# A change to a kernel

A Trainium2 kernel in raw Bass. Each change is traced through the code before it is run; then its result is given, and at the end why.

## The inputs

From the reference program:

~~~python
D_MODEL = 1024
BATCH = 1
SEQ = 256
DEPTH = 1
GRID_W = 64
CTX_LEN = 256
NH_M = 4
DQK_M = D_MODEL // 8
DV_M = D_MODEL // 4
MLSTM_CHUNK = 128
NH_D = 8
DH_D = D_MODEL // 16
Q_BLOCK = 128
ROPE_BASE = 10000.0
N_EXPERTS = 32
TOP_K = 4
D_FF = D_MODEL
SWIGLU_LIMIT = 7.0
SWIGLU_ALPHA = 1.702
EXPERT_BLOCK = 128
NORM_EPS = 1e-6
SPLIT_SIZES = (NH_M * DQK_M, NH_M * DQK_M, NH_M * DV_M, 4 * NH_M, NH_M * DV_M,
               NH_D * 2 * DH_D, NH_D * 2 * DH_D, NH_D * 2 * DH_D, D_MODEL, D_MODEL)
IN_COLS = sum(SPLIT_SIZES)
DEPTH_2 = 2
N_META = 16
BLOCK = 128
PAD = BLOCK - N_META
D_RNN = D_MODEL
LRU_BLOCKS = 8
LRU_BS = D_RNN // LRU_BLOCKS
LRU_C = 8.0
CONV_A = 4
N_Q_HEADS = 16
N_KV_HEADS = 2
HEAD_DIM = 64
Q_PER_KV = N_Q_HEADS // N_KV_HEADS
WINDOW = 128
Q_DIM = N_Q_HEADS * HEAD_DIM
KV_DIM = N_KV_HEADS * HEAD_DIM
EVEN_IN = 2 * D_RNN + Q_DIM + 2 * KV_DIM
EVEN_MIX = D_RNN + Q_DIM
D_SSM = 2 * D_MODEL
SSD_HEADDIM = 64
SSD_HEADS = D_SSM // SSD_HEADDIM
def setup_inputs(seed=0):
    out = dict(first_inputs(seed))
    for name, value in second_inputs(seed + 1).items():
        if name != "x":
            out[name + "_2"] = value
    return out
def setup_inputs(seed=0):
    import zlib
    import numpy as np
    out = dict(_drawn_inputs(seed))
    spreads = {}
    factors = {'mlstm_norm_g': 15.088,
     'diff_norm_g': 9.536,
     'router_b': 3.156,
     'exp_b1': 8.0,
     'exp_b2': 37.553,
     'l0_lru_b_a_2': 40.372,
     'l0_lru_b_x_2': 8.0,
     'l0_ffn_conv_b_2': 5.439,
     'l1_ssm_conv_b_2': 7.747,
     'l1_ffn_conv_b_2': 8.0,
     'norm2_g': 2.673}
    for name, (base, spread) in spreads.items():
        noise = np.random.default_rng([zlib.crc32(name.encode()), seed]).standard_normal(out[name].shape)
        drawn = base * np.exp(spread * noise) if base else spread * noise
        out[name] = jnp.asarray(drawn.astype(out[name].dtype))
    for name, factor in factors.items():
        out[name] = (out[name] * factor).astype(out[name].dtype)
    return out
~~~

## The kernel

This version passes the check below. Parts that the changes do not touch are left out, as marked.

~~~python
import math
from contextlib import ExitStack
import concourse.bass as bass
from concourse import mybir
import numpy as np
F32 = mybir.dt.float32
I32 = mybir.dt.int32
U32 = mybir.dt.uint32
ALU = mybir.AluOpType
ACT = mybir.ActivationFunctionType
AX_X = mybir.AxisListType.X
P = 128
D = 1024
KT = D // P
# ... lines 15 to 17 left out
NH_M, DV_M = 4, 256
NH_D, DH_D = 8, 64
LAM_INIT = 0.8 - 0.6 * math.exp(-0.3 * 0)
GRID_W, ROPE_BASE = 64, 10000.0
NE, TOPK, FF = 32, 4, 1024
LIMIT, ALPHA = 7.0, 1.702
GROUP = 32
# ... lines 25 to 77 left out
META = 16
L = META + T
# ... lines 80 to 82 left out
FT = FF2 // P
# ... lines 84 to 91 left out
R = 6
UW = 2048
NL = 2
def layout(items):
    at, out = 0, {}
# ... lines 97 to 116 left out
        at, n = CONST[name]
# ... lines 118 to 176 left out
        at, n = PARAM[name]
        out[:, at:at + n] = np.asarray(value).reshape(-1, n)
    both = np.stack([i["c"][0], i["c_ctx"]])
# ... lines 180 to 227 left out
def lay_out(i):
# ... lines 229 to 256 left out
    for n in (0, 1):
        out[f"w_up{n}"] = units(interleave(i[f"l{n}_ffn_w_up_2"]))
        out[f"w_down{n}"] = deep_units(i[f"l{n}_ffn_w_down_2"], 2)
    return {name: np.ascontiguousarray(a) for name, a in out.items()}
ARENA = 31744
LATE, LAST = META - 2, META
# ... lines 263 to 269 stand in the diff
    def __init__(self, eng, sem):
        self.eng, self.sem, self.n = eng, sem, 0
# ... lines 272 to 277 left out
        self.eng, self.sem, self.i, self.per, self.n = eng, sem, i, per, 0
# ... lines 279 to 286 left out
        self.unit = self.tile = self.out = self.norm = 0
def program(nc, dram, out):
    with ExitStack() as ctx:
# ... lines 290 to 292 left out
        def sem(name):
            if name not in sems:
                sems[name] = ctx.enter_context(nc.semaphore(name))
            return sems[name]
# ... lines 297 to 303 left out
        bank = ctx.enter_context(nc.psum_tensor("bank", [P, 8, 512], F32))
# ... lines 305 to 320 left out
        def prm(name, a=0, n=1):
            at = PARAM[name][0] + a
            return par[:, at:at + n]
# ... lines 324 to 337 left out
        tail, first_unit = [], {}
# ... lines 339 to 366 left out
        for n, unit in enumerate(order):
# ... lines 368 to 386 left out
        def tile_out(eng, at, last_in_unit):
            if last_in_unit:
                at.unit += 1
                eng.wait_ge(sem("unit_used"), at.unit)
            else:
                at.tile += 1
                eng.wait_ge(sem("tile_done"), at.tile)
            b = at.out % NL
            at.out += 1
            return bank[:, 6 + b, :], sem(f"bank_read{b}")
        def tile_skip(at, last_in_unit):
            if last_in_unit:
                at.unit += 1
            else:
                at.tile += 1
            at.out += 1
        def tile_taken(eng, at, last_in_unit):
            b, n = at.out % NL, at.out // NL + 1
            tile_skip(at, last_in_unit)
            eng.wait_ge(sem(f"bank_read{b}"), n)
        def project(pe, at, n_units, rhs, n, first=None, behind=None, a=0):
# ... lines 408 to 420 left out
        def quarters(s):
            v = ring[:, s, :].rearrange("p (q j c m) -> p c j q m", q=KT // 2, j=2, c=2)
            return v[:, 0, 0], v[:, 0, 1], v[:, 1, 0], v[:, 1, 1]
# ... lines 424 to 426 left out
        def project_seven(pe, at, n_units, a):
            h = (L - a) // 2
            b11, b21, b22 = halves(ub, 0, 0, a), halves(ub, 1, 0, a), halves(ub, 1, 1, a)
            for unit in range(n_units):
                s = slot_filled(pe, at)
                n, at.seven = at.seven, at.seven + 1
                a11, a12, a21, a22 = quarters(s)
                low, mid, high = SEVEN_BANKS[n % 2]
                if n >= 2:
                    pe.wait_ge(sem("seven_read"), n - 1)
# ... lines 437 to 441 left out
                product(low, 0, a11, b11)
# ... lines 443 to 455 stand in the diff
            for unit in range(n_units):
# ... lines 457 to 466 left out
        def project_deep(pe, at, parts, kt, rhs, n, outs=KT, first=None, done=None, a=0):
# ... lines 468 to 483 left out
        def norm_squares(act, src, dst, tiles=KT):
            for k in range(tiles):
                act.activation(dst(k), src(k), ACT.Square).then_inc(sem("squares"), 1)
        def norm_sums(pe, at, sq, n, tiles=KT):
# ... lines 488 to 492 left out
        def norm_root(act, at, dst, n, width, a=0):
# ... lines 494 to 541 left out
        cact = sb("cact", [P, 2 * KT, 16])
# ... lines 543 to 589 left out
        Place.at = 30720
# ... lines 591 to 606 left out
        most_f = take(1)
# ... lines 608 to 611 left out
        order_i = sb("order_i", [P, NE], I32)
        topi = sb("topi", [P, TT, 8], U32)
        most_i = sb("most_i", [P, 1], I32)
        Place.at = 0
# ... lines 616 to 634 left out
        Place.at = second
        up = take(2, 2, L + 2)
        cv = take(2, 2, L)
        gl = take(2, L)
        actF = take(FT, L)
        wsum = take(SUMS, 4, UW // 4)
        usum = take(4, KT // 2, L // 2, at=27136)
        Place.at = second
# ... lines 643 to 667 left out
        lru1 = sb("lru1", [P, KT])
        lru2 = sb("lru2", [P, KT])
        lru3 = sb("lru3", [P, KT])
        nlru = sb("nlru", [P, KT])
# ... lines 672 to 680 left out
        def _(sp):
            def fill(n, src, width):
                if n >= R:
                    sp.wait_ge(sem("unit_used"), n - R + 1)
                sp.dma_start(ring[:, n % R, 0:width], src).then_inc(sem(f"filled{n % R}"), 16)
            sp.dma_start(par[:, :], dram["params"]).then_inc(sem("par_loaded"), 16)
            sp.dma_start(xT, dram["xT"]).then_inc(sem("x_loaded"), 16)
            sp.dma_start(ctxT[:, :, :], dram["ctxT"]).then_inc(sem("x_loaded"), 16)
            sp.dma_start(con[:, 0:FIRST], dram["consts"][:, 0:FIRST]).then_inc(sem("ones_loaded"), 16)
            for n, (src, width) in enumerate(stream):
                fill(n, src, width)
            known = {0: 0}
            for n, (at, j) in enumerate(order):
# ... lines 694 to 700 stand in the diff
                elif s < len(spare):
                    sp.wait_ge(sem("phase"), 4 * 4)
                elif s == ES - 1:
                    sp.wait_ge(sem("merged"), 1)
                else:
                    sp.wait_ge(sem("unit_used"), MOE0 - (MOE0 - 1 - (s - len(spare))) % R)
# ... lines 707 to 713 stand in the diff
                sp.nop().then_inc(sem("more_used"), R)
                with sp.Fori(0, MORE) as b:
                    with sp.Fori(0, NE) as r:
                        e = sp.value_load(order_i[0:1, bass.ds(r, 1)], min_val=0, max_val=NE - 1)
                        for j in range(EU):
                            sp.wait_ge(sem("more_used"), (b * NE + r) * EU + (j + 1))
                            name, c = ("w_e1", j) if j < KT else ("w_e2", j - KT)
                            sp.dma_start(ring[:, j % R, :], dram[name][bass.ds(e, 1), c, :, :].rearrange("a p n -> (a p) n"))\
                              .then_inc(sem(f"expert_filled{j % R}"), 16)
                sp.wait_ge(sem("more_used"), R + MORE * NE * EU)
            with sp.Else():
                sp.nop()
            for j in range(R):
                name, count = last_use[len(spare) + (TAIL0 + j) % R]
                sp.wait_ge(sem(name), count)
                fill(TAIL0 + j, *tail[j])
            for n, (src, width) in enumerate(tail):
                if n >= R:
                    fill(TAIL0 + n, src, width)
            for k in range(0, KT, 2):
                sp.wait_ge(sem("h_ready"), 4 * KT + k + 2)
                sp.dma_start(out[:, k:k + 2, :], xT[:, k:k + 2, :]).then_inc(sem("stored"), 16)
            sp.wait_ge(sem("stored"), 16 * KT // 2)
        @block.scalar
        def _(act):
# ... lines 739 to 745 stand in the diff
                act.activation(sq.rearrange("p a (b c) -> p (a b) c", c=512)[:, k, T:2 * T], ctxT[:, k, :],
                               ACT.Square).then_inc(sem("squares"), 1)
# ... lines 748 to 750 left out
            act.activation(ada[:, 0, :], bank[:, 6, :], ACT.Copy).then_inc(sem("ada_copied"), 1)
            at.unit = KT
            for j in range(2):
                for k in range(KT):
                    act.wait_ge(sem("u_scaled"), KT * j + k + 1)
                    act.activation(u[:, k, j * T:(j + 1) * T], u[:, k, j * T:(j + 1) * T], ACT.Identity,
                                   bias=mod[:, k, j:j + 1]).then_inc(sem("u_ready"), 1)
            def copy_tiles(n_units, dst, width, func=ACT.Copy):
                for n in range(2 * n_units):
                    o, free = tile_out(act, at, n % 2 == 1)
                    act.activation(dst(n), o[:, 0:width], func).then_inc(free, 1)
            def copy_tokens(n_units, dst):
                for n in range(n_units):
                    for t in range(4):
                        o, free = tile_out(act, at, t == 3)
                        act.activation(dst[:, t, n * 256:(n + 1) * 256], o[:, 0:256], ACT.Copy).then_inc(free, 1)
# ... lines 767 to 770 left out
            act.activation(gt1[:, :, :], gt1[:, :, :], ACT.Exp, scale=-1.0).then_inc(sem("gate_step"), 1)
# ... lines 772 to 790 left out
            def gate_copy(n):
                free = tile_out(act, at, n % 2 == 1)[1]
# ... lines 793 to 805 left out
                       .then_inc(sem("ada_copied"), 1)
# ... lines 807 to 809 left out
            act.activation(ada[:, 1, :], bank[:, 6, :], ACT.Copy).then_inc(sem("ada_copied"), 1)
# ... lines 811 to 814 left out
            act.activation(rs8[:, 0:4, :], bank[:, 0:2, :].rearrange("p a (b c) -> p (a b) c", c=T), ACT.Sqrt,
                           bias=cst("eps"), scale=1.0 / DV_M).then_inc(sem("head_root"), 1)
# ... lines 817 to 825 left out
            for h in range(NH_D):
                if h >= 2:
                    act.wait_ge(sem("a_turned"), 2 * (h - 1))
                for j in range(4):
                    act.wait_ge(sem("negmax"), 4 * h + j + 1)
                    act.activation(PA[:, h % 2, j, :], bank[:, j, :], ACT.Exp, bias=nm[:, h % 2, j:j + 1],
                                   scale=DH_D ** -0.5, accum_out=den[:, h % 2, j:j + 1]).then_inc(sem("probs"), 1)
# ... lines 833 to 845 left out
            act.activation(rs8[:, :, :], bank[:, 0:4, :].rearrange("p a (b c) -> p (a b) c", c=T), ACT.Sqrt,
                           bias=cst("eps"), scale=1.0 / (2 * DH_D)).then_inc(sem("head_root"), 1)
# ... lines 848 to 850 left out
            act.wait_ge(sem("bank_read0"), at.out // NL)
# ... lines 852 to 879 left out
            for i, (ka, kb) in enumerate(LEAD_PARTS):
                act.wait_ge(sem("gathered"), i + 1)
                for k in range(ka, kb):
                    ins = act.activation(xe[:, 0, k, 0:LEAD], bank[:, i, (k - ka) * LEAD:(k - ka + 1) * LEAD], ACT.Identity,
                                         bias=mod[:, 24 + k, 0:1])
# ... lines 885 to 915 left out
            def sigmoid(g):
# ... lines 917 to 919 left out
                act.activation(sgm[:, g % 2, :], hg[:, g % 2, :], ACT.Sigmoid, scale=ALPHA).then_inc(sem("sig_ready"), 1)
# ... lines 921 to 928 left out
            for n in range(NI + 2):
                before = ITEMS[n - 1][1] if 1 <= n <= NI else []
                quad, chunk = quad_due(n), chunk_due(n)
                if n == 1:
                    act.wait_ge(sem("bias_step"), 1)
# ... lines 934 to 940 stand in the diff
                if before:
# ... lines 942 to 957 left out
            with act.If(most > 0):
                more_barrier(act, 1)
                with act.Fori(0, MORE) as b:
                    with act.Fori(0, NE) as r:
# ... lines 962 to 970 left out
                        act.wait_ge(sem("more_used"), i * EU + (R + KT))
                        for g in range(2):
                            act.activation(ht[:, g, :], bank[:, 4 + g, :], ACT.Copy).then_inc(sem("ht_ready"), 1)
                        for g in range(2):
                            act.wait_ge(sem("h_biased"), i * 2 + (GROUPS + g + 1))
                            act.activation(sgm[:, g, :], hg[:, g, :], ACT.Sigmoid, scale=ALPHA).then_inc(sem("sig_ready"), 1)
                        act.wait_ge(sem("more_used"), i * EU + (R + EU))
# ... lines 978 to 988 left out
            def first_tiles():
                for k in range(KT):
                    act.wait_ge(sem("x2_ready"), k + 1)
                    act.activation(ym[:, k, META:], xT[:, k, :], ACT.Copy, scale=fin_g[:, k:k + 1]).then_inc(sem("ug_ready"), 1)
                    act.activation(sqb[:, k, META:], xT[:, k, :], ACT.Square, scale=fin_w[:, k:k + 1]).then_inc(sem("squares"), 1)
# ... lines 994 to 1001 left out
                act.activation(rs2, bank[:, 4, 0:T], ACT.Sqrt, bias=cst("eps"), scale=1.0 / D).then_inc(sem("norm_root"), 1)
            def pre_tiles(g, a=0):
                for k in range(KT):
                    act.wait_ge(sem("h_ready"), at.h + k + 1)
                    act.activation(ym[:, k, a:], hT[:, k, a:], ACT.Copy, scale=prm(g, k)).then_inc(sem("ug_ready"), 1)
# ... lines 1007 to 1009 left out
            def result_tiles(parts, g, a=0):
                sqrt_table()
                for k in range(KT):
                    for _ in range(parts - 1):
                        at.unit += 1
                    o, free = tile_out(act, at, True)
                    act.activation(sqb[:, k, a:], o[:, a:L], ACT.Square).then_inc(sem("squares"), 1)
                    act.activation(ym[:, k, a:], o[:, a:L], ACT.Copy, scale=prm(g, k)).then_inc(free, 1)
                norm_root(act, at, rsb[:, a:], L, D, a)
            at.seven = 0
            def seven_first(b, a):
                h = (L - a) // 2
                low = SEVEN_BANKS[at.seven % 2][0]
                at.seven += 1
                at.unit += 1
                act.wait_ge(sem("unit_used"), at.unit)
                act.activation(up[:, b, 0, 2 + a:].rearrange("p (l t) -> p l t", l=2),
# ... lines 1027 to 1043 stand in the diff
                at.ffn += FT
            def ffn_gelu(j, a):
                act.wait_ge(sem("ffn_conv"), at.ffn + j + 1)
                act.activation(gl[:, j % 2, a:], cv[:, j % 2, 0, a:], ACT.Gelu_apprx_tanh).then_inc(sem("ffn_gelu"), 1)
            at.ffn = 0
# ... lines 1049 to 1055 stand in the diff
                act.activation(rg[:, n, :], bank[:, b, 0:L], ACT.Sigmoid, bias=prm("lru_ba", n))
                act.activation(ig[:, n, :], bank[:, b + 1, 0:L], ACT.Sigmoid, bias=prm("lru_bx", n))\
                   .then_inc(sem("lru_gate_read"), 1)
            for n in range(8):
                if n < 2:
                    tile_skip(at, n % 2 == 1)
                else:
                    o, free = tile_out(act, at, n % 2 == 1)
                    act.activation(xr[:, n, 3:], o[:, 0:L], ACT.Copy).then_inc(free, 1)
                if n >= 3:
                    lru_sigmoids(n - 3)
            def gate_tile(n):
                o, free = tile_out(act, at, n % 2 == 1)
                act.activation(ga[:, n, :], o[:, 0:L], ACT.Copy).then_inc(free, 1)
            for n in range(3):
# ... lines 1071 to 1077 stand in the diff
            act.wait_ge(sem("lru_tanh"), 8)
            for n in range(8):
                act.activation(rg[:, n, :], rg[:, n, :], ACT.Exp, scale=nlru[:, n:n + 1]).then_inc(sem("lru_decay"), 1)
            for n in range(4, 8):
                gate_tile(n)
            act.wait_ge(sem("bank_read0"), at.out // 2)
# ... lines 1084 to 1086 left out
            o, free = tile_out(act, at, False)
            act.activation(k0[:, :], o[:, 0:L], ACT.Copy).then_inc(free, 1)
            act.wait_ge(sem("lru_ratio"), 8)
            act.activation(th[:, :, :], th[:, :, :], ACT.Sqrt, scale=2.0).then_inc(sem("lru_root"), 1)
            o, free = tile_out(act, at, True)
            act.activation(v0[:, 0:2, :], o[:, 0:2 * P].rearrange("p (a b) -> p a b", a=2), ACT.Copy)
            act.activation(v0[0:META, 2, :], o[0:META, 2 * P:3 * P], ACT.Copy).then_inc(free, 1)
            def swa_exp(i):
                act.wait_ge(sem("swa_negmax"), i + 1)
                b = i % 4
                for t, (a, z) in enumerate(swa_spans(i)):
                    act.activation(sc[:, b, a:z], sc[:, b, a:z], ACT.Exp, bias=snm[:, b, t:t + 1],
                                   scale=HD ** -0.5, accum_out=sden[:, b, t:t + 1])
                n = len(swa_spans(i))
                act.activation(ssk[:, b, 0:n], snm[:, b, 0:n], ACT.Exp, bias=prm("sinks", i)).then_inc(sem("swa_exp"), 1)
# ... lines 1102 to 1118 left out
            for j in range(10):
# ... lines 1120 to 1122 left out
                if j < 8:
                    o, free = tile_out(act, at, j % 2 == 1)
# ... lines 1125 to 1144 left out
            for n in range(2, ST):
                o, free = tile_out(act, at, n % 2 == 1)
# ... lines 1147 to 1160 left out
            for n in range(CT):
                o, free = tile_out(act, at, n % 2 == 1)
# ... lines 1163 to 1194 left out
        def _(dve):
# ... lines 1196 to 1199 left out
            def modulation(g, b):
# ... lines 1201 to 1203 left out
                bias = prm("ada_b", 16 * g, 16).rearrange("p (q c) -> p q c", q=4)
# ... lines 1205 to 1269 left out
            def divide(i):
# ... lines 1271 to 1274 left out
                for j in range(2):
                    dst = aout[:, 2 * h + j, :] if d == 0 else tmp[:, j, :]
# ... lines 1277 to 1345 left out
            for p in range(4):
                for branch in range(2):
                    for c in range(2):
                        n = 2 * p + c
                        dve.wait_ge(sem("gate_sig"), 2 * n + branch + 1)
                        o, free = tile_out(dve, at, c == 1)
# ... lines 1352 to 1354 left out
                        else:
                            dve.tensor_tensor(tmg, o[:, 0:T], gb[:, n, :], ALU.mult).then_inc(free, 1)
                            dve.wait_ge(free, (at.out + 1) // NL)
# ... lines 1358 to 1361 left out
            for k in range(8):
                o, free = tile_out(dve, at, k % 2 == 1)
                dve.scalar_tensor_tensor(out=xT[:, k, :], in0=o[:, 0:T], scalar=mod[:, 16 + k, 0:1], in1=xT[:, k, :],
                                         op0=ALU.mult, op1=ALU.add).then_inc(free, 1)
# ... lines 1366 to 1399 left out
            chain(dve.tensor_tensor(rank[0:2 * NE, :], rank[0:2 * NE, :], cst("half")[0:2 * NE, :], ALU.add))
# ... lines 1401 to 1407 stand in the diff
                chain(dve.tensor_tensor(pg[:, t, 0:NE], pg[:, t, 0:NE], chosen[:, t, 0:NE], ALU.mult))
                chain(dve.reduce_sum(gsum[:, t:t + 1], pg[:, t, 0:NE], AX_X))
                chain(dve.reciprocal(gsum[:, t:t + 1], gsum[:, t:t + 1]))
                dve.tensor_scalar(pg[:, t, 0:NE], pg[:, t, 0:NE], gsum[:, t:t + 1], None, ALU.mult)\
# ... lines 1412 to 1418 stand in the diff
            def select(c):
# ... lines 1420 to 1448 left out
            def bias(part, e):
                return b1P[:, part * KT:(part + 1) * KT, e:e + 1].rearrange("p (q c) o -> p c q o", c=2)\
                          .to_broadcast([P, 2, 4, GROUP])
            def activate(g, n, i):
# ... lines 1453 to 1455 left out
                biased = step(dve.tensor_tensor(four(gate), four(bank[:, 6, 0:256]), bias(0, e), ALU.add))
                linear = step(dve.tensor_tensor(four(lin), four(bank[:, 6, 256:512]), bias(1, e), ALU.add))
# ... lines 1458 to 1463 left out
                gated = step(dve.scalar_tensor_tensor(out=lin, in0=lin, scalar=1.0, in1=gate, op0=ALU.add, op1=ALU.mult))
                dve.wait_ge(sem("moe_step"), gated)
# ... lines 1466 to 1468 left out
                dst = actT[:, n % 2, :, i * GROUP:(i + 1) * GROUP] if i < 2 else third[:, :, :]
                dst = dst.rearrange("p (q c) t -> p c q t", c=2)
                dve.tensor_tensor(dst, four(lin), four(sgm[:, g % 2, :]), ALU.mult).then_inc(sem("act_ready"), 1)
            select(0)
            for n in range(NI + 2):
                before = ITEMS[n - 1][1] if 1 <= n <= NI else []
                quad, chunk = quad_due(n), chunk_due(n)
# ... lines 1476 to 1482 stand in the diff
                if before:
# ... lines 1484 to 1490 left out
            with dve.If(most > 0):
# ... lines 1492 to 1494 left out
                for t in range(TT):
                    ins = dve.tensor_tensor(gp[:, t, NE:2 * NE], gp[:, t, NE:2 * NE], over[:, :], ALU.subtract)
                ins.then_inc(sem("more_start"), 1)
                dve.wait_ge(sem("more_start"), 2)
                with dve.Fori(0, MORE) as b:
                    dve.tensor_scalar(gp[:, :, NE:2 * NE], gp[:, :, NE:2 * NE], -2.0 * GROUP, None, ALU.add).then_inc(sem("more_pass"), 1)
                    with dve.Fori(0, NE) as r:
# ... lines 1502 to 1512 left out
                        for g in range(2):
# ... lines 1514 to 1524 left out
                            dst = actT[:, 0, :, g * GROUP:(g + 1) * GROUP].rearrange("p (q c) t -> p c q t", c=2)
# ... lines 1526 to 1539 left out
            def scaled_tile(dst, last_in_unit, a):
                o, free = tile_out(dve, at, last_in_unit)
                dve.tensor_tensor(dst, o[:, a:L], rsb[:, a:], ALU.mult).then_inc(free, 1)
# ... lines 1543 to 1549 left out
            def post_norm(a=0):
                norm_inverse(dve, at, chain, rsb[:, a:])
                for k in range(KT + 1):
                    if k < KT:
                        dve.tensor_tensor(ym[:, k, a:], ym[:, k, a:], rsb[:, a:], ALU.mult).then_inc(sem("post_scaled"), 1)
                    if k > 0:
                        dve.wait_ge(sem("post_scaled"), at.post + k)
                        dve.tensor_tensor(hT[:, k - 1, a:], hT[:, k - 1, a:], ym[:, k - 1, a:], ALU.add)\
                           .then_inc(sem("h_ready"), 1)
                at.post += KT
            def conv(dst, src, w, b, taps, last, a=0):
                chain(dve.tensor_scalar(dst, src[:, a:L], w(0), b, ALU.mult, ALU.add))
                for k in range(1, taps):
                    ins = dve.scalar_tensor_tensor(out=dst, in0=src[:, a + k:k + L], scalar=w(k), in1=dst,
                                                   op0=ALU.mult, op1=ALU.add)
                    if k < taps - 1 or last is None:
                        chain(ins)
                    else:
                        ins.then_inc(last, 1)
            at.seven = 0
            def unit_halves(a):
# ... lines 1571 to 1574 left out
                chain(dve.tensor_tensor(usum[:, 0, :, 0:h], b12, b11, ALU.subtract))
                dve.tensor_tensor(usum[:, 2, :, 0:h], b22, b12, ALU.subtract)
                chain(dve.tensor_tensor(usum[:, 1, :, 0:h], b22, usum[:, 0, :, 0:h], ALU.subtract))
                dve.tensor_tensor(usum[:, 3, :, 0:h], b21, usum[:, 1, :, 0:h], ALU.subtract).then_inc(sem("halves_ready"), 1)
            at.summed = 0
            def weight_sums(unit):
                n, at.summed = at.summed, at.summed + 1
                a11, a12, a21, a22 = quarters(unit % R)
# ... lines 1583 to 1592 stand in the diff
                n, at.seven = at.seven, at.seven + 1
                low, mid, high = SEVEN_BANKS[n % 2]
                at.unit += 1
                dve.wait_ge(sem("seven_first"), at.seven)
                v = up[:, b, :, 2 + a:].rearrange("p c (l t) -> p c l t", l=2)
                start = second + 2 * b * (L + 2) + 2 + a + h
                inner = arena[:, start:start + 2 * (L + 2 - h)].rearrange("p (x t) -> p x t", x=2)[:, :, 0:h]
                def two(b, part):
                    return bank[:, b, part * h:(part + 2) * h].rearrange("p (x t) -> p x t", x=2)
                def both(b, part):
                    return bank[:, b, part * h:(part + 1) * h].unsqueeze(1).to_broadcast([P, 2, h])
                chain(dve.tensor_tensor(v[:, 0], v[:, 0], two(low, 1), ALU.add))
                chain(dve.tensor_tensor(v[:, 1, 0], v[:, 0, 1], bank[:, mid, 0:h], ALU.add))
                chain(dve.tensor_tensor(v[:, :, 1], inner, both(mid, 1), ALU.add))
# ... lines 1607 to 1637 stand in the diff
            at.unit = TAIL0
            at0 = at.out
            chain(dve.memset(xr[:, :, 0:3], 0.0))
            pre_norm(lambda c: xr[:, c, 3:])
            for n in range(8):
                if n < 2:
                    dve.wait_ge(sem(f"bank_read{(at0 + n) % NL}"), (at0 + n) // NL + 1)
                else:
                    o, free = tile_out(dve, at, n % 2 == 1)
                    dve.wait_ge(free, (at.out + 1) // NL)
# ... lines 1648 to 1659 stand in the diff
                chain(dve.tensor_scalar(mix[:, n, :], th[:, n, :], 1.0, None, ALU.add))
                chain(dve.reciprocal(mix[:, n, :], mix[:, n, :]))
# ... lines 1662 to 1748 left out
            for n in range(CT):
                o, free = tile_out(dve, at, n % 2 == 1)
# ... lines 1751 to 1813 left out
        def _(pool):
# ... lines 1815 to 1839 left out
            def add_squares(step, done, a=0):
                for k in range(1, KT - 1):
# ... lines 1842 to 1855 stand in the diff
            at = Count()
            def ada_unit(k, b):
                s = slot_filled(pe, at)
                for q in range(4):
                    mm = pe.matmul(bank[q * 32:(q + 1) * 32, b, :],
                                   cact[:, 2 * k:2 * k + 2, :],
                                   ring[:, s, q * 512:(q + 1) * 512], start=(k == 0), stop=(k == KT - 1))
                mm.then_inc(sem("unit_used"), 1)
                at.unit += 1
            def ada_turn(row, b):
# ... lines 1866 to 1872 stand in the diff
                if n == 2:
# ... lines 1874 to 1876 left out
                    mm = pe.matmul(bank[:, NB_NORM, :], ones, squares[:, k, :], start=(k == 0), stop=(k == KT - 1))
# ... lines 1878 to 1884 stand in the diff
            def u_all(k):
# ... lines 1886 to 1921 left out
            pe.wait_ge(sem("bank_read0"), at.out // 2)
# ... lines 1923 to 1927 left out
            def m_rows(i):
# ... lines 1929 to 1931 left out
                pe.matmul(bank[:, 2 + i % 2, :], cst("ident", h, 1).to_broadcast([P, P]), crow[:, d, :, :],
                          start=True, stop=True).then_inc(sem("m_rows"), 1)
            def gate_tile(n):
# ... lines 1935 to 1937 left out
                pe.wait_ge(sem(f"bank_read{last % NL}"), last // NL + 1)
# ... lines 1939 to 1946 left out
            for i in range(8):
                h = i // 2
                if i < 7:
                    m_rows(i + 1)
# ... lines 1951 to 1957 stand in the diff
                    gate_tile(i)
# ... lines 1959 to 1973 left out
            for k in range(KT):
                pe.wait_ge(sem("squares"), at.norm + k + 1)
                h = k // 2
                mm = pe.matmul(bank[:, h // 2, (h % 2) * T:(h % 2 + 1) * T], ones, sq8[:, k, :],
# ... lines 1978 to 1984 stand in the diff
            pe.matmul(bank[:, 4, 0:2], ones, lamc[:, 0:2], start=True, stop=True).then_inc(sem("lambda_step"), 1)
            arrive(pe)
# ... lines 1987 to 2154 left out
            def w2(n):
                e, groups, first, last = ITEMS[n]
                pe.wait_ge(sem("act_ready"), groups[-1] + 1)
                for j in range(4):
# ... lines 2159 to 2161 left out
                    for c in range(2):
                        k = 2 * j + c
                        for i, g in enumerate(groups):
# ... lines 2165 to 2178 left out
            for n in range(NI + 2):
                before = ITEMS[n - 1][1] if 1 <= n <= NI else []
                quad, chunk = quad_due(n), chunk_due(n)
                if n == 1:
                    pe.wait_ge(sem("bias_loaded"), 32)
# ... lines 2184 to 2190 stand in the diff
                    if n < NI:
                        w1_step(n, k)
# ... lines 2193 to 2283 left out
            with pe.Else():
                pe.nop()
# ... lines 2286 to 2296 left out
                    at.norm += KT
            def result_sum(out):
# ... lines 2299 to 2305 stand in the diff
                      .then_inc(sem("norm_sum"), 1)
                    at.norm += KT
# ... lines 2308 to 2325 left out
            def ffn(a=0, a2=0):
                pre_unit(a)
                for j in range(1, FT):
                    if j in SEVENS:
                        project_seven(pe, at, 1, a)
                    else:
                        project(pe, at, 1, lambda k: ub[:, k, a:], L, first=ub_first if j == 1 else None, a=a)
                at.ub += KT
                at.ffn += FT
                at.a = a2
                project_deep(pe, at, 2, FT // 2, lambda k: actF[:, k, a2:], L, done=result_sum, a=a2,
                             first=lambda k: pe.wait_ge(sem("ffn_act"), at.ffn - FT + k + 1))
# ... lines 2338 to 2541 left out
        chain(dve.scalar_tensor_tensor(out=q, in0=q, scalar=1.0 / n, in1=e, op0=ALU.add, op1=ALU.mult))
    chain(dve.scalar_tensor_tensor(out=q, in0=q, scalar=1.0, in1=s, op0=ALU.add, op1=ALU.mult))
# ... lines 2544 to 2556 left out
~~~

## The check

Each version is built for the chip and then run in the instruction-level simulator with its race detector on. The run must end, and the outputs must be finite and agree with the reference within bounds. A version can fail by a data race, a semaphore race, a deadlock, NaN or inf, wrong values, a read of memory that it has not written, or a refusal by the build. The simulator fills memory that was never written with NaN and refuses most reads of bytes that still belong to an earlier tile. The race detector takes semaphore waits and drains, with what follows from them, as order. Queue order serves between TensorE's matmuls and transposes, except in the row-tile case below; on another engine it does not order a compute instruction's write after an earlier compute instruction's read, whatever the distance. It also counts as data races, when nothing orders them, two engines on one PSUM bank and 32-partition quadrant, reads included; two matmuls from different row tiles of one tiling mode into one bank and quadrant; and two Pool instructions in which different Q7 cores both read or both write the same 16 partitions, the cores being counted from each operand's start partition. A wait on an engine's compute instruction covers its earlier compute instructions. Most reads of SBUF or PSUM bytes last written under another tensor's name are refused, padding included.

## Change 1, to the kernel above

~~~diff
--- before.py
+++ after.py
@@ -263,7 +263,7 @@
 LAST_PHASE = 5
 DECAYS = 6
 MERGE0 = (56, 48, 80)
-SEVENS = range(3, FT - 2, 2)
+SEVENS = range(3, FT - 1)
 SUMS = 2
 SEVEN_BANKS = ((0, 1, 2), (3, 4, 5))
 class Chain:
@@ -443,13 +443,13 @@
                 product(low, 1, a12, b21)
                 pe.wait_ge(sem("halves_ready"), n // len(SEVENS) + 1)
                 product(high, 1, a22, usum[:, 3])
-                pe.wait_ge(sem("sums_ready"), 4 * n + 1)
+                pe.wait_ge(sem("sums_ready"), 3 * n + 1)
                 product(mid, 1, wsum[:, n % SUMS, 0, :].rearrange("p (q m) -> p q m", m=P), usum[:, 0])
-                pe.wait_ge(sem("sums_ready"), 4 * n + 2)
+                pe.wait_ge(sem("sum_pooled"), n + 1)
                 product(mid, 0, wsum[:, n % SUMS, 2, :].rearrange("p (q m) -> p q m", m=P), usum[:, 2])
-                pe.wait_ge(sem("sums_ready"), 4 * n + 3)
+                pe.wait_ge(sem("sums_ready"), 3 * n + 2)
                 product(low, 2, wsum[:, n % SUMS, 1, :].rearrange("p (q m) -> p q m", m=P), usum[:, 1])
-                pe.wait_ge(sem("sums_ready"), 4 * n + 4)
+                pe.wait_ge(sem("sums_ready"), 3 * n + 3)
                 product(high, 0, wsum[:, n % SUMS, 3, :].rearrange("p (q m) -> p q m", m=P), b22).then_inc(sem("unit_used"), 1)
                 at.unit += 1
         def project_tokens(pe, at, n_units, lhs, tiles, behind=None):
@@ -694,7 +694,7 @@
                 s = slot_of[at, j]
                 if at not in known:
                     if len(known) == 1:
-                        sp.wait_ge(sem("order_known"), 1)
+                        sp.wait_ge(sem("route_known"), 1)
                     known[at] = sp.value_load(order_i[0:1, at:at + 1], min_val=0, max_val=NE - 1)
                 if n >= ES:
                     sp.wait_ge(sem(released[n - ES][2]), released[n - ES][3])
@@ -707,7 +707,7 @@
                 name, c = ("w_e1", j) if j < KT else ("w_e2", j - KT)
                 sp.dma_start(slot(s), dram[name][bass.ds(known[at], 1), c, :, :].rearrange("a p n -> (a p) n"))\
                   .then_inc(sem(f"expert_filled{s}"), 16)
-            sp.wait_ge(sem("most_known"), 1)
+            sp.wait_ge(sem("route_known"), 2)
             most = sp.value_load(most_i[0:1, 0:1], min_val=0, max_val=T)
             with sp.If(most > 0):
                 sp.wait_ge(sem("w2_item"), NI)
@@ -739,7 +739,7 @@
             at = Count()
             chain = Chain(act, sem("act_chain"))
             act.wait_ge(sem("par_loaded"), 16)
-            act.activation(cact[:, :, :], prm("c", 0, 16).unsqueeze(2).to_broadcast([P, 16, 16]), ACT.Silu).then_inc(sem("c_ready"), 1)
+            act.activation(cact[:, :, :], prm("c", 0, 16).unsqueeze(2).to_broadcast([P, 16, 16]), ACT.Silu).then_inc(sem("ada_copied"), 1)
             act.wait_ge(sem("x_loaded"), 32)
             for k in range(KT):
                 act.activation(sq.rearrange("p a (b c) -> p (a b) c", c=512)[:, k, 0:T], xT[:, k, :], ACT.Square)
@@ -934,7 +934,7 @@
                     act.activation(b1P[:, :, :], bank[:, 7, :].rearrange("p (a b) -> p a b", a=2 * KT), ACT.Copy)\
                        .then_inc(sem("pgT_ready"), 1)
                 if n == 2:
-                    act.wait_ge(sem("most_known"), 1)
+                    act.wait_ge(sem("route_known"), 2)
                     most = act.value_load(most_i[0:1, 0:1], min_val=0, max_val=T)
                 if 2 <= n:
                     results(n - 2)
@@ -1027,17 +1027,31 @@
                                bank[:, low, 0:h].unsqueeze(1).to_broadcast([P, 2, h]), ACT.Copy).then_inc(sem("seven_first"), 1)
             def ffn(n, a=0, a2=0):
                 pre_tiles(f"f{n}_pre", a)
+                def last_tap(j, c, src):
+                    i = 2 * j + c
+                    act.activation(cv[:, j % 2, c, a2:], src, ACT.Identity, scale=prm(f"f{n}_cw", 2 * 44 + i),
+                                   bias=prm(f"f{n}_cb", i)).then_inc(sem("ffn_tap"), 1)
                 for j in range(FT):
                     if j >= 2:
                         act.wait_ge(sem("ffn_conv"), at.ffn + j - 1)
                     if j in SEVENS:
                         seven_first(j % 2, a)
+                        if j >= 2:
+                            act.wait_ge(sem("ffn_act"), at.ffn + j - 1)
+                        act.wait_ge(sem("seven_read"), at.seven)
+                        for c in range(2):
+                            last_tap(j, c, up[:, j % 2, c, 2 + a2:])
                     for c in range(0 if j in SEVENS else 2):
                         if j == 0:
-                            tile_skip(at, c == 1)
+                            tile_taken(act, at, c == 1)
+                            last_tap(j, c, up[:, 0, c, 2 + a2:])
                         else:
                             o, free = tile_out(act, at, c == 1)
-                            act.activation(up[:, j % 2, c, 2 + a:], o[:, a:L], ACT.Copy).then_inc(free, 1)
+                            act.activation(up[:, j % 2, c, 2 + a:], o[:, a:L], ACT.Copy)
+                            if j >= 2 and c == 0:
+                                act.wait_ge(sem("ffn_act"), at.ffn + j - 1)
+                            last_tap(j, c, o[:, a2:L])
+                            act.nop().then_inc(free, 1)
                     if j >= 1:
                         ffn_gelu(j - 1, a2)
                 ffn_gelu(FT - 1, a2)
@@ -1049,7 +1063,7 @@
             act.dma_start(wlru[:, :, :, :], dram["w_lru"]).then_inc(sem("lru_loaded"), 16)
             first_tiles()
             chain(act.activation(lru1[:, :], prm("lru_lam", 0, 8), ACT.Abs))
-            act.activation(lru1[:, :], lru1[:, :], ACT.Exp, scale=-1.0).then_inc(sem("lam_exps"), 1)
+            act.activation(lru1[:, :], lru1[:, :], ACT.Exp, scale=-1.0).then_inc(sem("lru_step"), 1)
             def lru_sigmoids(n):
                 act.wait_ge(sem("lru_gates"), n + 1)
                 b = 2 * (n % 2)
@@ -1071,7 +1085,7 @@
                 gate_tile(n)
                 lru_sigmoids(n + 5)
             act.wait_ge(sem("lru_gate_read"), 8)
-            act.wait_ge(sem("nlru_ready"), 1)
+            act.wait_ge(sem("lru_step"), 2)
             for n in range(8):
                 act.activation(th[:, n, :], rg[:, n, :], ACT.Tanh, scale=lru2[:, n:n + 1]).then_inc(sem("lru_tanh"), 1)
             gate_tile(3)
@@ -1401,7 +1415,7 @@
             dve.tensor_scalar(perm[0:2 * NE, :], cst("ranks")[0:2 * NE, :], rank[0:2 * NE, :], None, ALU.is_equal)\
                .then_inc(sem("route_step"), 1)
             dve.wait_ge(sem("route_step"), 5)
-            dve.tensor_copy(order_i[0:1, :], bank[0:1, 7, NE:2 * NE]).then_inc(sem("order_known"), 1)
+            dve.tensor_copy(order_i[0:1, :], bank[0:1, 7, NE:2 * NE]).then_inc(sem("route_known"), 1)
             chain(dve.tensor_tensor(over[0:1, :], bank[0:1, 7, 2 * NE:3 * NE], cst("caps")[0:1, :], ALU.subtract))
             for t in range(TT):
                 dve.wait_ge(sem("gate_exps"), t + 1)
@@ -1412,7 +1426,7 @@
                    .then_inc(sem("gate_ready"), 1)
             chain(dve.reduce_max(most_f[0:1, :], over[0:1, :], AX_X))
             chain(dve.tensor_scalar(most_f[0:1, :], most_f[0:1, :], 0.0, None, ALU.max))
-            dve.tensor_copy(most_i[0:1, :], most_f[0:1, :]).then_inc(sem("most_known"), 1)
+            dve.tensor_copy(most_i[0:1, :], most_f[0:1, :]).then_inc(sem("route_known"), 1)
             chain(dve.tensor_copy(slots[:, :], cst("slot")))
             dve.wait_ge(sem("route_step"), 7)
             chain(dve.tensor_copy(gp[:, :, :], bank[:, 7, 0:4 * NE].rearrange("p (a b) -> p a b", a=TT)))
@@ -1476,7 +1490,7 @@
                 if n == 1:
                     dve.wait_ge(sem("pgT_ready"), 2)
                 if n == 2:
-                    dve.wait_ge(sem("most_known"), 1)
+                    dve.wait_ge(sem("route_known"), 2)
                     most = dve.value_load(most_i[0:1, 0:1], min_val=0, max_val=T)
                 if quad is not None and quad < QUADS - 1:
                     select_gates(quad)
@@ -1583,10 +1597,9 @@
                 s1, s2, s3, s4 = [wsum[:, n % SUMS, i, :].rearrange("p (q m) -> p q m", m=P) for i in range(4)]
                 dve.wait_ge(sem(f"filled{unit % R}"), 16 * (unit // R + 1))
                 dve.tensor_tensor(s1, a21, a22, ALU.add).then_inc(sem("sums_ready"), 1)
-                dve.tensor_tensor(s3, a11, a21, ALU.subtract).then_inc(sem("sums_ready"), 1)
-                dve.wait_ge(sem("sums_ready"), 4 * n + 1)
+                dve.wait_ge(sem("sums_ready"), 3 * n + 1)
                 dve.tensor_tensor(s2, s1, a11, ALU.subtract).then_inc(sem("sums_ready"), 1)
-                dve.wait_ge(sem("sums_ready"), 4 * n + 3)
+                dve.wait_ge(sem("sums_ready"), 3 * n + 2)
                 dve.tensor_tensor(s4, a12, s2, ALU.subtract).then_inc(sem("sums_ready"), 1)
             def seven_tiles(b, a):
                 h = (L - a) // 2
@@ -1607,31 +1620,28 @@
                 dve.tensor_tensor(inner, inner, two(high, 0), ALU.add).then_inc(sem("seven_read"), 1)
                 dve.wait_ge(sem("seven_read"), at.seven)
             def ffn(n, a=0, a2=0):
-                at0 = at.out
                 chain(dve.memset(up[:, :, :, 0:2], 0.0))
                 pre_norm(lambda c: up[:, 0, c, 2 + a:], a)
                 unit_halves(a)
-                def gated(j):
-                    dve.wait_ge(sem("ffn_gelu"), at.ffn + j + 1)
-                    dve.tensor_tensor(actF[:, j, a2:], gl[:, j % 2, a2:], cv[:, j % 2, 1, a2:], ALU.mult)\
-                       .then_inc(sem("ffn_act"), 1)
+                def taps(j, c):
+                    i, dst, src = 2 * j + c, cv[:, j % 2, c, a2:], up[:, j % 2, c, :]
+                    dve.wait_ge(sem("ffn_tap"), 2 * (at.ffn + j) + c + 1)
+                    chain(dve.scalar_tensor_tensor(out=dst, in0=src[:, a2:L], scalar=prm(f"f{n}_cw", i), in1=dst,
+                                                   op0=ALU.mult, op1=ALU.add))
+                    ins = dve.scalar_tensor_tensor(out=dst, in0=src[:, a2 + 1:1 + L], scalar=prm(f"f{n}_cw", 44 + i), in1=dst,
+                                                   op0=ALU.mult, op1=ALU.add)
+                    if c == 1:
+                        ins.then_inc(sem("ffn_conv"), 1)
                 for j in range(FT):
+                    if j in SEVENS:
+                        seven_tiles(j % 2, a)
+                    elif j > 0:
+                        for c in range(2):
+                            tile_skip(at, c == 1)
+                    if j + 2 in SEVENS:
+                        weight_sums(first_unit[f"w_up{n}"] + j + 2)
                     for c in range(2):
-                        if j == 0:
-                            dve.wait_ge(sem(f"bank_read{(at0 + c) % NL}"), (at0 + c) // NL + 1)
-                        elif j not in SEVENS:
-                            o, free = tile_out(dve, at, c == 1)
-                            dve.wait_ge(free, (at.out + 1) // NL)
-                        elif c == 0:
-                            seven_tiles(j % 2, a)
-                        i = 2 * j + c
-                        conv(cv[:, j % 2, c, a2:], up[:, j % 2, c, :], lambda k: prm(f"f{n}_cw", k * 44 + i),
-                             prm(f"f{n}_cb", i), 3, sem("ffn_conv") if c == 1 else None, a2)
-                    if j >= 1:
-                        gated(j - 1)
-                    if j + 3 in SEVENS:
-                        weight_sums(first_unit[f"w_up{n}"] + j + 3)
-                gated(FT - 1)
+                        taps(j, c)
                 at.ffn += FT
             at.ffn = 0
             at.ub = KT
@@ -1648,12 +1658,12 @@
                 conv(xc[:, n, :], xr[:, n, :], lambda k: prm("lru_cw", k * 8 + n), prm("lru_cb", n), 4, sem("xc_ready"))
             for n in range(18):
                 tile_skip(at, n % 2 == 1)
-            dve.wait_ge(sem("lam_exps"), 1)
+            dve.wait_ge(sem("lru_step"), 1)
             log1p(dve, chain, lru1[:, :], lru3[:, :], nlru[:, :])
             chain(dve.tensor_scalar(lru2[:, :], prm("lru_lam", 0, 8), -1.0, 0.0, ALU.mult, ALU.max))
             chain(dve.tensor_tensor(lru2[:, :], lru2[:, :], lru1[:, :], ALU.add))
             chain(dve.tensor_scalar(lru2[:, :], lru2[:, :], LRU_C, None, ALU.mult))
-            dve.tensor_scalar(nlru[:, :], lru2[:, :], -1.0, None, ALU.mult).then_inc(sem("nlru_ready"), 1)
+            dve.tensor_scalar(nlru[:, :], lru2[:, :], -1.0, None, ALU.mult).then_inc(sem("lru_step"), 1)
             chain(dve.tensor_scalar(nsink[:, :], prm("sinks", 0, HEADS2 + 2), -1.0, None, ALU.mult))
             def lru_input(n):
                 dve.wait_ge(sem("lru_tanh"), n + 1)
@@ -1842,14 +1852,33 @@
                     pool.wait_ge(sem("squares"), done + k + 1)
                     pool.tensor_tensor(sqb[:, 0, a:], sqb[:, 0, a:], sqb[:, k, a:], ALU.add).then_inc(sem("square_part"), 1)
                     pool.wait_ge(sem("square_part"), (KT - 2) * step + k)
-                pool.nop().then_inc(sem("square_sum"), 1)
+            def ffn(n, a2):
+                def gated(j):
+                    pool.wait_ge(sem("ffn_gelu"), n * FT + j + 1)
+                    pool.tensor_tensor(actF[:, j, a2:], gl[:, j % 2, a2:], cv[:, j % 2, 1, a2:], ALU.mult).then_inc(sem("ffn_act"), 1)
+                for k, j in enumerate(SEVENS):
+                    unit, m = first_unit[f"w_up{n}"] + j, n * len(SEVENS) + k
+                    a11, a12, a21, a22 = quarters(unit % R)
+                    pool.wait_ge(sem(f"filled{unit % R}"), 16 * (unit // R + 1))
+                    if m >= SUMS:
+                        pool.wait_ge(sem("seven_read"), m - SUMS + 1)
+                    pool.tensor_tensor(wsum[:, m % SUMS, 2, :].rearrange("p (q m) -> p q m", m=P), a11, a21, ALU.subtract)\
+                        .then_inc(sem("sum_pooled"), 1)
+                    if k == 0:
+                        for i in range(j - 2):
+                            gated(i)
+                    gated(j - 2)
+                for j in range(FT - 3, FT):
+                    gated(j)
             add_squares(0, 5 * KT)
+            ffn(0, 0)
             add_squares(1, 7 * KT)
             phase(pool, 5)
             for n in range(ST):
                 pool.wait_ge(sem("ssm_y_read"), n + 1)
                 pool.tensor_tensor(zs[:, n, LATE:], zs[:, n, LATE:], xb[:, n, LATE:], ALU.mult).then_inc(sem("ssm_gated"), 1)
             add_squares(2, 9 * KT + ST, LATE)
+            ffn(1, LAST)
             add_squares(3, 11 * KT + ST, LAST)
         @block.tensor
         def _(pe):
@@ -1866,7 +1895,7 @@
                 for c in range(4):
                     mm = pe.transpose(bank[:, b, c * P:(c + 1) * P], row(c), ident)
                 mm.then_inc(sem("ada_turned"), 1)
-            pe.wait_ge(sem("c_ready"), 1)
+            pe.wait_ge(sem("ada_copied"), 1)
             squares = sq.rearrange("p a (b c) -> p (a b) c", c=512)
             for n in range(KT):
                 ada_unit(n, 6)
@@ -1878,7 +1907,7 @@
                 if n == 5:
                     mm.then_inc(sem("norm_sum"), 1)
             at.norm += KT
-            pe.wait_ge(sem("ada_copied"), 1)
+            pe.wait_ge(sem("ada_copied"), 2)
             ada_turn(lambda c: ada[:, 0, c * P:(c + 1) * P], 7)
             def u_lat(k):
                 return u[:, k, lat]
@@ -1951,7 +1980,7 @@
                 if i % 2 == 1:
                     gate_tile(i)
                 if i == 4:
-                    pe.wait_ge(sem("ada_copied"), 2)
+                    pe.wait_ge(sem("ada_copied"), 3)
                 for n in (2 * i, 2 * i + 1):
                     ada_unit(n % KT, 6)
                 if i % 2 == 0:
@@ -1978,7 +2007,7 @@
                                start=(k % 2 == 0), stop=(k % 2 == 1))
             at.norm += KT
             mm.then_inc(sem("head_sums"), 1)
-            pe.wait_ge(sem("ada_copied"), 3)
+            pe.wait_ge(sem("ada_copied"), 4)
             ada_turn(lambda c: ada[:, 0, c * P:(c + 1) * P], 2)
             ada_turn(lambda c: ada[:, 1, c * P:(c + 1) * P], 3)
             pe.wait_ge(sem("lambda_step"), 1)
@@ -2184,7 +2213,7 @@
                     pe.wait_ge(sem("xe_ready"), NLEAD + 4)
                 if n == 2:
                     pe.wait_ge(sem("bias_loaded"), 32)
-                    pe.wait_ge(sem("most_known"), 1)
+                    pe.wait_ge(sem("route_known"), 2)
                     pe.wait_ge(sem("u2tok_ready"), 2 * TT)
                     most = pe.value_load(most_i[0:1, 0:1], min_val=0, max_val=T)
                 for k in range(KT):
@@ -2299,7 +2328,7 @@
                 if out == KT - 1:
                     a = at.a
                     at.post += 1
-                    pe.wait_ge(sem("square_sum"), at.post)
+                    pe.wait_ge(sem("square_part"), (KT - 2) * at.post)
                     pe.matmul(bank[:, NB_NORM, a:L], ones, sqb[:, 0, a:], start=True, stop=False)
                     pe.wait_ge(sem("squares"), at.norm + KT)
                     pe.matmul(bank[:, NB_NORM, a:L], ones, sqb[:, KT - 1, a:], start=False, stop=True)\
~~~

### Trace

1. The hunks, in order.
- `SEVENS` becomes `range(3, FT - 1)`. The 44 columns per tap give FT = 22, so j = 3..20, 18 units. Plain units are j = 0, 1, 2, 21.
- PE `project_seven`: `sums_ready` counts 3 per unit, and `wsum[.., 2]` is gated by new `sum_pooled`.
- SP, ACT, DVE, PE: `order_known` and `most_known` merge into `route_known` (1, 2).
- ACT: `c_ready` folds into `ada_copied`, and PE's waits become 1, 2, 3, 4.
- ACT `ffn`: new `last_tap` writes `cv`, reading `up` or PSUM bank 6/7, and increments `ffn_tap`. `free` moves to `act.nop()`.
- `lam_exps` and `nlru_ready` merge into `lru_step`.
- DVE `weight_sums` drops `s3`. DVE `ffn` keeps two taps, drops `gated` and the `bank_read` waits, and runs sums at j + 2.
- Pool gains `ffn` (`s3`, `gated`) and loses `square_sum`. PE waits on `square_part`.

2. Merged semaphores. Can a wait be met by the wrong increment?
- `route_known`: both increments are DVE copies, `order_i` first and `most_i` second, so value 2 covers `most_i`.
- `ada_copied`: the printed increments are Silu (1), `ada[:, 0]` (2), line 806 (3), `ada[:, 1]` (4), all on ACT, matching PE's shifted waits.
- `lru_step`: ACT's Exp gives 1, DVE waits 1 and then gives 2, which ACT waits for.
- `square_part`: k = 1..6 gives 6 per call, and `(KT - 2) * at.post` = 6, 12, 18, 24 meets the last add of each of the four calls.

3. `wsum` slots. DVE writes sum n for unit j + 2, so n = j − 1 in the first `ffn`: j = 1 → n 0 slot 0, j = 2 → n 1 slot 1, j = 3 → n 2 slot 0, j = 18 → n 17 slot 1. Is slot 0 free at j = 3? `seven_tiles` runs first and waits `seven_first` ≥ 1, which ACT gives after `unit_used` for unit 3, incremented by the last product reading `wsum`. Pool's m = 2 waits `seven_read` ≥ 1, later in the same chain. PE's waits 3n+1, 3n+2, 3n+3 match `s1`, `s2`, `s4`, and `sum_pooled` ≥ n+1 matches `s3`. The ring slot is refilled only after `unit_used`, which follows all four waits.

4. Progress and counts. Pool runs sum 0, `gated(0)`, `gated(1)`, sum 1, `gated(2)`, and so on to j = 20 with `gated(18)`, then 19, 20, 21: 22 increments of `ffn_act`.
- ACT j = 2 needs `ffn_act` ≥ 1, so `gated(0)`, which needs `ffn_gelu` ≥ 1 (given at ACT j = 1) and the fill of unit +3. That fill needs `unit_used` from three units before the `ffn`.
- ACT j = 3 needs `ffn_act` ≥ 2, so `gated(1)`, from the gelu at the end of ACT j = 2.
- PE unit 4 needs sum 1, which Pool issues after `gated(1)`.
- ACT j = 10 needs `gated(8)`, which Pool reaches after sum 7, waiting `seven_read` ≥ 6 from unit 8.
Every wait points to an earlier j, so no cycle forms.

5. `cv`, `gl`, `up`.
- `last_tap(j)` overwrites `cv[j % 2]` after `ffn_act` ≥ j − 1, that is `gated(j − 2)`, which itself followed `gelu(j − 2)`. Both old readers are done.
- DVE `taps` waits `ffn_tap` ≥ 2j + c + 1, which also covers ACT's earlier Copy into `up`.
- The unchained second tap of c = 0 is covered by `ffn_conv` on the c = 1 tap.
- `gelu(21)` overwrites `gl[1]` after `ffn_act` ≥ 20, that is `gated(19)`.
- At j = 0, ACT reads `up[:, 0, c]` after `tile_taken` waits on the `bank_read` that DVE's `scaled_tile` write increments. DVE's removed wait is replaced through `ffn_tap`.
- In seven units, ACT reads `up` after `seven_read` ≥ `at.seven`. The rewrite two trips later follows `ffn_conv`, which follows `ffn_tap`.
These accesses are ordered.

6. Values and operands. The old conv is w0·src[a2:L] + b + w1·src[a2+1:] + w2·src[a2+2:]. ACT now gives w2·`up[2 + a2:]` + b with column `2 * 44 + i`, and DVE adds columns `i` and `44 + i`. `o[:, a2:L]` is the same token range as `up[.., 2 + a2:]`, of width L − a2. Scale and bias are `[128, 1]` SBUF operands. Pool touches only `ring`, `wsum`, `gl`, `cv` and `actF`, all SBUF and all from partition 0, so each Q7 core stays on its own partitions. No buffer is added. Semaphore names go down by six and up by four.

7. The plain tiles and `free`. Before, the release sat on the reader: `act.activation(up[...], o[:, a:L], ACT.Copy).then_inc(free, 1)`. Now two activations read `o`, the Copy and `last_tap(j, c, o[:, a2:L])`, and the release is `act.nop().then_inc(free, 1)`.
- `o` is `bank[:, 6 + b, :]` with b = `at.out % 2`. With `at.out` = t at j = 1: c = 0 takes bank 6 + t % 2, c = 1 the other bank, and j = 2, c = 0 takes bank 6 + t % 2 again.
- Does the increment of `bank_read{b}` mean both reads have finished? The Trainium skill, in "PSUM — Partial Sum Buffer", says a `nop` runs on the sequencer, which waits only for earlier instructions to be dispatched. An increment on a trailing nop, with no wait or drain before it that covers those instructions, is not a completion signal; the page puts the increment on the engine instruction or on a drain.
- No `act.wait_ge(sem("ffn_tap"), ...)` stands between `last_tap` and the nop. The removed Pool nop differed: it came directly after a wait on `square_part`.

8. Does PE learn of these reads by another path? The body of `project` is left out. Its printed call for j = 2 passes `first=None`, and `bank_read` is the only release that `tile_out` returns for banks 6 and 7. The completion of `last_tap` goes to `ffn_tap`, which only DVE waits on, and PE's first printed wait on later DVE work is in `project_seven` at j = 4. So PE's matmuls of j = 2, c = 0 into bank 6 + t % 2 are released by the nop while ACT's reads from j = 1, c = 0 can still be in flight. That is a TensorE write against a ScalarE read on one bank, in all four quadrants. It repeats for c = 1.

9. Does the check's rule that a wait covers an engine's earlier instructions rescue it? That rule fits instructions that complete in order on the datapath. The nop does not reach the datapath, so its increment carries only what ACT has waited for, and neither read is among that. This reading of the detector is the main uncertainty.

10. Weighing. Counts, slots, progress and values hold in steps 2 to 6. The one open fault is the release of banks 6 and 7 on a nop. The missing order is present on every schedule and is first met at j = 1 → 2 of the first `ffn`. Wrong `up` or `cv` values would only follow from it. The forecast is a data race between ACT's PSUM reads and PE's next write to the same bank.

Verdict before the run: it fails with a data race (chance of passing: 27 in 100).

### Result

The version failed with a data race.

~~~text
PsumBankConflict: PSUM bank conflict (core 0): PE WRITE(bank) and the earlier Activation READ(bank) both use PSUM bank 6, partitions 0-31, and nothing orders them: the earlier instruction is Activation instruction #897 and engine PE is only synchronized with Activation instructions through #893.
Prior Instruction I-4859 : ACT Activation out=[dt.float32@arena_set+8440:[[31744, 128], [1, 272]]] in=[dt.float32@bank_set+3072:[[4096, 128], [1, 272]], dt.float32@par_set+404:[[848, 128], [1, 1]], dt.float32@par_set+360:[[848, 128], [1, 1]], 0] func=ActivationFunctionType.Identity  update:S[ffn_tap]++1
Current Instruction I-18116 :  PE Matmult wait:S[bank_read0]>=71 out=[dt.float32@bank_set+3072:[[4096, 128], [1, 272]]] in=[dt.float32@arena_set:[[31744, 128], [1, 272]], dt.float32@ring_set+2048:[[12288, 128], [1, 128]]] start_tensor_calc=True stop_tensor_calc=False tile_size=(128, 128) tile_position=(0, 0) 
~~~

## Trying a fix

Steps 7 and 8 found this: Activation #897 (I-4859) is `last_tap` reading bank 6, and PE's `bank_read0` >= 71 was met by the `act.nop()`, leaving it ordered only through #893. The completed Copy must release the bank; `last_tap` can read the copied `up` instead.

~~~diff
--- before.py
+++ after.py
@@ -1048,9 +1048,9 @@
                         else:
                             o, free = tile_out(act, at, c == 1)
-                            act.activation(up[:, j % 2, c, 2 + a:], o[:, a:L], ACT.Copy)
+                            act.activation(up[:, j % 2, c, 2 + a:], o[:, a:L], ACT.Copy).then_inc(free, 1)
                             if j >= 2 and c == 0:
                                 act.wait_ge(sem("ffn_act"), at.ffn + j - 1)
-                            last_tap(j, c, o[:, a2:L])
-                            act.nop().then_inc(free, 1)
+                            act.wait_ge(free, (at.out + 1) // NL)
+                            last_tap(j, c, up[:, j % 2, c, 2 + a2:])
                     if j >= 1:
                         ffn_gelu(j - 1, a2)
~~~

The Copy becomes the only reader of the bank, and its completion carries the release. For tile t, `at.out` is t + 1 after `tile_out`, so the wait asks for t // 2 + 1, the count of that Copy; it also orders the read of `up`. The next rewrite of `up` still follows `ffn_conv`, after `ffn_tap`. The remaining risk is a second fault hidden behind this one, such as Pool's early `wsum` write into the shared arena. Chance of passing: 77 in 100.

The patched version passed the check.

The run confirms that the race is gone and that the check shows no second fault; the patched version was not run on a chip. The patch cures the fault: the release sits on the completed Copy, the one ACT read of the bank there. It gives up `last_tap` reading PSUM directly in plain units with j ≥ 1, and ACT now waits for its own Copy, an order that the read of `up` needs.

## Why change 1 failed

The deciding rule comes from the Trainium skill, "PSUM — Partial Sum Buffer": an increment on a trailing `nop` is not a completion signal; the page puts it on the engine instruction itself or on a drain. Before the change, `free` sat on the Copy itself, ACT's only read of that tile.

A chip would be exposed too (not run): the same page reports `PSUM_COLLISION` and wrong reads for a TensorE write against a ScalarE read of one bank and quadrant.

The trace in hindsight. Step 7 decided it, by the right cause. Step 8 rested on the left-out body of `project`; the message confirms that PE's matmul waits on `bank_read0`. The doubt in step 9 is settled: the nop's increment did not cover the read. Step 2 rested on left-out lines for the `ada_copied` order, and step 6 on printed columns only. The patch changes none of the counts in steps 2 to 4, and the patched version passed with them. In step 4, "Every wait points to an earlier j" is too wide: in a seven unit DVE waits for `seven_first`, ACT for `seven_read` and DVE again for `ffn_tap`, all of the same j. These waits follow one another in that order, so they form no cycle. The trace named no second fault, and the run showed none.

To carry over. When a change adds a second reader of a PSUM tile, check that the bank's release increment sits on the last engine instruction that reads it, on a later one that covers it, or on a drain. A trailing nop serves only behind a wait that covers the completion of those reads, or behind an explicit drain. If the readers are reordered or moved to a copy, recheck every wait that relied on the old order.
